# A change to a kernel

A Trainium2 kernel in raw Bass for eight cores. Each change is traced through the code before it is run; then its result is given, and at the end why.

## The inputs

From the reference program:

~~~python
D_MODEL = 2048
BATCH = 8
SEQ = 2048
DEPTH = 1
DEC_BATCH = 16
DEC_SEQ = 2048
PAST_LEN = 128
D_MIX = 2048
ATTN_HEADS = 8
ATTN_KV_HEADS = 2
ATTN_HEAD_DIM = 128
ATTN_WIDTH = ATTN_HEADS * ATTN_HEAD_DIM
KV_WIDTH = ATTN_KV_HEADS * ATTN_HEAD_DIM
MLSTM_HEADS = 4
MLSTM_QK_DIM = 128
MLSTM_V_DIM = 256
MLSTM_QK_WIDTH = MLSTM_HEADS * MLSTM_QK_DIM
MLSTM_WIDTH = MLSTM_HEADS * MLSTM_V_DIM
N_GATE_COLS = 4 * MLSTM_HEADS
GRID_W = 64
ROPE_THETA = 10000.0
Q_BLOCK = 128
CHUNK = 128
EPS = 1e-6
IN_SPLITS = (ATTN_WIDTH, KV_WIDTH, KV_WIDTH, ATTN_WIDTH,
             MLSTM_QK_WIDTH, MLSTM_QK_WIDTH, MLSTM_WIDTH, MLSTM_WIDTH, MLSTM_WIDTH,
             N_GATE_COLS)
D_IN_PROJ = ATTN_WIDTH + 2 * KV_WIDTH + ATTN_WIDTH + 2 * MLSTM_QK_WIDTH + 3 * MLSTM_WIDTH + N_GATE_COLS
kernel_name = "hymba_attn_mlstm_bidir_encoder"
def setup_inputs(seed: int = 0) -> dict:
    key = jax.random.key(seed)
    ks = jax.random.split(key, 9)
    x_prompt = jax.random.normal(ks[0], (BATCH, SEQ, D_MODEL), jnp.float32)
    x_sample = jax.random.normal(ks[1], (DEC_BATCH, DEC_SEQ, D_MODEL), jnp.float32)
    norm_g = 1.0 + 0.02 * jax.random.normal(ks[2], (DEPTH, D_MODEL), jnp.float32)
    w_in = jax.random.normal(ks[3], (DEPTH, D_MODEL, D_IN_PROJ), jnp.float32) * (D_MODEL ** -0.5)
    fb = jnp.linspace(3.0, 6.0, MLSTM_HEADS, dtype=jnp.float32)
    zb = jnp.zeros((MLSTM_HEADS,), jnp.float32)
    gate_base = jnp.concatenate([zb, fb, zb, fb])
    b_gates = gate_base[None, :] + 0.1 * jax.random.normal(ks[4], (DEPTH, N_GATE_COLS), jnp.float32)
    q_norm_g = 1.0 + 0.02 * jax.random.normal(ks[5], (DEPTH, ATTN_HEAD_DIM), jnp.float32)
    k_norm_g = 1.0 + 0.02 * jax.random.normal(ks[6], (DEPTH, ATTN_HEAD_DIM), jnp.float32)
    mlstm_norm_g = 1.0 + 0.02 * jax.random.normal(ks[7], (DEPTH, MLSTM_WIDTH), jnp.float32)
    w_out = jax.random.normal(ks[8], (DEPTH, D_MIX, D_MODEL), jnp.float32) * (D_MIX ** -0.5)
    return {"x_prompt": x_prompt, "x_sample": x_sample, "norm_g": norm_g, "w_in": w_in,
            "b_gates": b_gates, "q_norm_g": q_norm_g, "k_norm_g": k_norm_g,
            "mlstm_norm_g": mlstm_norm_g, "w_out": w_out}
~~~

## The kernel

This version passes the check below. Parts that the changes do not touch are left out, as marked.

~~~python
import numpy as np
from contextlib import ExitStack
import ml_dtypes
import concourse.bass as bass
import concourse.mybir as mybir
from concourse.bass_utils import run_bass_kernel_spmd
F32 = mybir.dt.float32
BF16 = mybir.dt.bfloat16
ALU = mybir.AluOpType
AF = mybir.ActivationFunctionType
AX = mybir.AxisListType
D = 2048
SEQ = 2048
NT = SEQ // 128
KC = D // 128
# ... lines 16 to 33 left out
    for nm, (src, cols) in W_TILES.items():
# ... lines 35 to 68 left out
def build_program(nseq=SEQ_PER_CORE):
    nc = bass.Bass("TRN2", target_bir_lowering=False)
    def din(name, shape, dt=F32):
        return nc.dram_tensor(name, shape, dt, kind="ExternalInput").ap()
# ... lines 73 to 78 stand in the diff
    k_norm_g = din("k_norm_g", [1, 128])
    mlstm_norm_g = din("mlstm_norm_g", [128, 8])
    c_bf = din("c_bf", [128, 384], BF16)
    c_f32 = din("c_f32", [128, 4, 128])
    c_col = din("c_col", [128, 1])
# ... lines 84 to 90 stand in the diff
            return es.enter_context(nc.sbuf_tensor(name, shape, dt))
        def sem(name):
            return es.enter_context(nc.semaphore(name))
        hT = sb("hT", [128, NT, KC, 128], BF16)
        mixT = sb("mixT", [128, KC, SEQ], BF16)
# ... lines 96 to 99 left out
        gcol = sb("gcol", [128, KC], F32)
# ... lines 101 to 104 left out
        eXl = sb("g_eXl", [128, NT, 8], F32)
        thr = sb("g_thr", [128, NT, 8], F32)
# ... lines 107 to 112 stand in the diff
        nhalf = ccol[:, 0:1]
        def bank(i):
            return PP[i // 2][:, 512 * (i % 2):512 * (i % 2) + 512]
        def bankb(i):
            return PP[i // 2].bitcast(BF16)[:, 1024 * (i % 2):1024 * (i % 2) + 1024]
        def csl(c):
            return slice(c * 128, (c + 1) * 128)
        mixflat = mixT[:, :, :].rearrange("p k t -> p (k t)")
        arflat = arena[:, :]
        def carve(region, off, shape, dt):
            n = int(np.prod(shape[1:]))
            nb = n * (4 if dt == F32 else 2)
            base, size = (arflat, ARENA) if region == 'ar' else (mixflat, 65536)
            assert off % 4 == 0 and off + nb <= size, (region, off, nb)
            v = base[:, off // 2:(off + nb) // 2]
            if dt == F32:
                v = v.bitcast(F32)
            if len(shape) == 3:
                v = v.rearrange("p (a b) -> p a b", a=shape[1])
            return v
        xin = [carve('ar', 8192 * i, [128, D], F32) for i in range(3)] + [carve('mx', 8192 * i, [128, D], F32) for i in range(2)]
# ... lines 134 to 140 stand in the diff
        NPT = 6
        PT = [carve('ar', o, [128, 1024], BF16) for o in (0, 2048, 4096, 6144, 24576, 26624)]
# ... lines 143 to 149 stand in the diff
        t2 = [carve('mx', 24576 + 1536 * i, [128, 3, 128], F32) for i in range(2)]
        tab = [carve('ar', 38912 + 1024 * i, [128, 2, 128], F32) for i in range(2)]
        qr = [carve('mx', 29696 + 768 * i, [128, 3, 128], BF16) for i in range(4)]
        spair = [PP[0], PP[1]]
# ... lines 154 to 168 left out
        ob = [carve('ar', 23552 + 512 * i, [128, 256], BF16) for i in range(2)]
        soz = [carve('ar', 24576 + 2048 * i, [128, 512], F32) for i in range(2)]
# ... lines 171 to 177 stand in the diff
        w_first = [sem("w_first%d" % i) for i in range(4)]
# ... lines 179 to 198 stand in the diff
            return 64 * s + 16 * p + T + 1
        def vz(s, p, T):
            return 64 * s + 16 * p + T + 1
        def vt(s, t):
# ... lines 203 to 212 stand in the diff
            return 64 * s + 16 * h + c + 1
# ... lines 214 to 249 left out
        def nheads(p):
            return 3 if p % 2 == 0 else 2
# ... lines 252 to 294 left out
        for s_ in range(nseq):
# ... lines 296 to 299 left out
        def at(s, t, kind):
            return [(p, T, b) for k, p, T, b in ready.get((s, t), []) if k == kind]
        def zt(s, p, T):
            return zp[T] if early(s, p, T) else zb[T % 8]
        def where(t):
            p, r = divmod(t, 64)
            n, j = divmod(r, 8)
            return p, n % 2, n // 2, j
# ... lines 308 to 319 stand in the diff
            ring = {6: None, 7: None}
# ... lines 321 to 331 left out
            def q_unit(s, p, T, b):
                nh = nheads(p)
                ncol = 512 if nh == 3 else 256
                W = wslot(qname(p), s)
                if T == 0 and s + p > 0:
                    pe.wait_ge(weights_in(qname(p), s), vw(qname(p), s))
                if p == 0:
# ... lines 339 to 345 stand in the diff
                for kc in range(KC):
                    if s + p + T == 0 and kc % 4 == 0:
                        pe.wait_ge(w_first[kc // 4], 16)
# ... lines 349 to 352 left out
            def z_unit(s, p, T, b, half=0):
                W = wslot('Z%d' % p, s)
# ... lines 355 to 404 left out
            def scores(s, t):
                p, hh, qb, j = where(t)
                if t >= 2:
# ... lines 408 to 419 stand in the diff
                pe.wait_ge(a_ex, vt(s, t))
                if t % 128 == 0:
                    pe.wait_ge(g_two, 2 * s + t // 128 + 1)
                for k in range(2):
# ... lines 424 to 428 left out
                    for u in range(2):
                        for e in range(2):
                            qi = 2 * k + e
# ... lines 432 to 591 left out
            def outputs(s, h):
                W = wslot('OZ%d' % h, s)
                pe.wait_ge(weights_in('OZ%d' % h, s), vw('OZ%d' % h, s))
                for c in range(NT):
# ... lines 596 to 607 left out
                    for kc in range(KC):
# ... lines 609 to 613 left out
                        if c >= 2 and kc == (11 if c == 2 else 3):
                            out_transpose(s, h, c - 2)
# ... lines 616 to 621 stand in the diff
                    W = wslot('OUT%d' % nb, s)
# ... lines 623 to 630 stand in the diff
                        pe.wait_ge(d_y, 64 * s + k - 3)
# ... lines 632 to 641 stand in the diff
                attention(s)
# ... lines 643 to 646 left out
        def scalar_program():
            def x_square(s, T, src, junk):
                b = T % 2
                if s == 0:
                    act.wait_ge(ld_x[T % 5], 16 * (T // 5 + 1))
                    if T >= 3:
# ... lines 653 to 666 stand in the diff
            def x_scale(s, T, src, dst):
                b = T % 2
                act.wait_ge(g_rs, vp(s, T))
                act.wait_ge(a_ss, vp(s, T))
                act.activation(dst[:, 0:1024], src[:, 0:1024], AF.Copy, scale=st[:, 4 + b:5 + b]).then_inc(a_xs, 1)
            def q_square(s, p, T, b):
                nh = nheads(p)
                pv = bank(b)
                c_ss = 8 + 4 * (T % 2)
                act.wait_ge(d_xg, vq(s, p, T))
                if vq(s, p, T) > 2:
                    act.wait_ge(d_rq, vq(s, p, T) - 2)
                if p == 0 and T >= 4:
# ... lines 680 to 689 stand in the diff
                    a = act.copy(vx[p // 2][:, T, 0:128], pv[:, 384:512])
                a.then_inc(a_qs, 1)
            def z_tanh(s, p, T, b):
                act.wait_ge(p_z, vz(s, p, T))
# ... lines 694 to 749 left out
            def attention(s):
                lf, tA = gt["lf"].rearrange("p t c -> p (t c)"), gt["tA"].rearrange("p t c -> p (t c)")
                for t in range(-1, 257):
# ... lines 753 to 774 left out
                    if t == GT + 32:
                        act.wait_ge(d_g, vg(s, 32))
                        act.activation(thr[:, :, :].rearrange("p t c -> p (t c)"), tA, AF.Exp, scale=-1.0).then_inc(a_g, 1)
# ... lines 778 to 788 stand in the diff
                    act.wait_ge(p_qk, 32 * s + 8 * h + 2 * (3 - tb) + 1)
                    act.activation(qTm[:, 512 * tb:512 * tb + 512], bank(1), AF.Copy, scale=128.0 ** -0.5).then_inc(a_mq, 1)
                    for c in range(4 * tb + 3, 4 * tb - 1, -1):
                        i = 15 - c
                        b = (6, 7, 2, 3)[i % 4]
# ... lines 794 to 808 stand in the diff
                        act.wait_ge(d_so, vh(s, h, c - 1))
                        if c >= 3:
                            act.wait_ge(p_ot, vh(s, h, c - 3))
                        act.activation(ob[i], soz[i][:, 0:256], AF.Square, accum_out=st[:, 64 + i:65 + i]).then_inc(a_os, 1)
                    if c < NT:
                        i = c % 2
                        act.wait_ge(d_hr, vh(s, h, c))
# ... lines 816 to 838 left out
        def vector_program():
# ... lines 840 to 845 left out
            def x_scale(s, T, src, dst):
                b = T % 2
                dve.wait_ge(g_rs, vp(s, T))
                dve.wait_ge(a_ss, vp(s, T))
                dve.tensor_scalar(dst[:, 1024:2048], src[:, 1024:2048], st[:, 4 + b:5 + b], None, ALU.mult).then_inc(d_xs, 1)
# ... lines 851 to 864 left out
            def q_cos(s, p, T):
                nh, r = nheads(p), T % 2
# ... lines 867 to 872 left out
            def q_sum(s, p, T):
                nh, r = nheads(p), T % 2
# ... lines 875 to 880 left out
                dve.wait_ge(d_t1, vq(s, p, T))
                dve.tensor_tensor(t1[r][:, 0:nh, :], t1[r][:, 0:nh, :], t2[r][:, 0:nh, :], ALU.add).then_inc(d_ta, 1)
            def q_evict(s, T):
                tp = bankb(2)[:, 0:384].rearrange("p (h e) -> p h e", h=3)
# ... lines 885 to 890 stand in the diff
            def early_gate(T):
                dve.wait_ge(a_th, vz(0, 0, T + 1))
                dve.scalar_tensor_tensor(zpair[T // 2], zpair[T // 2], 1.0, bank(6 + T // 2 % 2), ALU.add, ALU.mult).then_inc(d_z, 2)
# ... lines 894 to 918 left out
            def block_end(s, b):
# ... lines 920 to 927 stand in the diff
                        dve.reciprocal(den[0], acc[0][:, :, 128:129].rearrange("p q e -> p (q e)")).then_inc(d_r4, 1)
                        dve.wait_ge(d_r4, vb(s, b))
                    else:
                        dve.wait_ge(p_pv, vt(s, 8 * b + 7))
# ... lines 932 to 938 stand in the diff
                    else:
                        v.then_inc(d_n5, 1)
            def gate_steps(s, t):
# ... lines 942 to 995 left out
                elif t == GT + 29:
                    dve.wait_ge(a_g, 5 * s + 3)
                    dve.tensor_tensor(tA, gi, bb, ALU.subtract).then_inc(d_g, 1)
                    dve.wait_ge(d_g, vg(s, 29))
                    dve.tensor_tensor(tA, tA, Mx, ALU.subtract).then_inc(d_g, 1)
                elif t == GT + 31:
                    dve.wait_ge(a_g, 5 * s + 4)
# ... lines 1003 to 1009 stand in the diff
# ... lines 1010 to 1012 left out
                            if kind == 'A':
                                q_gain(s, pw, T, b)
                                q_cos(s, pw, T)
                                q_sum(s, pw, T)
# ... lines 1017 to 1022 stand in the diff
                    for p, T, b in at(s, t - 1, 'A'):
# ... lines 1024 to 1032 left out
            def state_b(s, h, c):
                pd = bank(5)[:, 0:257]
# ... lines 1035 to 1041 stand in the diff
                else:
                    dve.wait_ge(g_csb, vst(s, h, c + 1))
                    dve.wait_ge(d_ub, vst(s, h, c + 1))
                    dve.scalar_tensor_tensor(Ub, Ub, lam[:, c, 4 + h:5 + h], pd, ALU.mult, ALU.add).then_inc(d_ub, 1)
            def masks(s, h, c, src):
                for d in range(2):
                    v = dve.scalar_tensor_tensor(Pm[c % 2][d], src, eX[:, c, 4 * d + h:4 * d + h + 1], maskb[d], ALU.mult, ALU.mult)
                v.then_inc(d_pm, 1)
            def pre_var(s, h, tb, place):
# ... lines 1051 to 1060 stand in the diff
                    dve.tensor_copy(kTm[:, 512 * tb:512 * tb + 512], bank(0)).then_inc(d_mk, 1)
                    for c in range(4 * tb + 3, 4 * tb - 1, -1):
# ... lines 1063 to 1074 left out
                        v.then_inc(d_kx, 1)
                        if c + 2 < NT:
# ... lines 1077 to 1088 stand in the diff
                if 60 * s + 15 * h + c > 0:
# ... lines 1090 to 1095 left out
            def outputs(s, h):
                for c in range(NT + 1):
# ... lines 1098 to 1110 left out
                    if c < NT:
# ... lines 1112 to 1114 left out
                        den = pNd[:, :, 256:257].rearrange("p d e -> p (d e)")
# ... lines 1116 to 1128 left out
                    if c < NT:
                        i = c % 2
                        dve.wait_ge(a_h, vh(s, h, c))
                        dve.wait_ge(d_hr, vh(s, h, c))
                        dve.scalar_tensor_tensor(hA[i], PP[i][:, 512:768], st[:, 61 + 12 * i:62 + 12 * i], hA[i], ALU.mult, ALU.add).then_inc(d_h, 1)
                    if c > 0:
# ... lines 1135 to 1140 stand in the diff
                for k in range(64):
                    b = k % 4
                    dve.wait_ge(p_o, 64 * s + k + 1)
                    dve.wait_ge(ld_res[b], 16 * (16 * s + k // 4 + 1))
# ... lines 1145 to 1156 stand in the diff
                attention(s)
# ... lines 1158 to 1161 left out
        def gpsimd_program():
# ... lines 1163 to 1172 stand in the diff
                pool.wait_ge(d_xg, vq(s, p, T))
# ... lines 1174 to 1178 left out
            def q_root(s, p, T):
                nh, r = nheads(p), T % 2
# ... lines 1181 to 1263 left out
            def states(s, h):
# ... lines 1265 to 1276 left out
                for i in range(NT):
# ... lines 1278 to 1282 left out
                    if i % 4 == 2 and pre(s, h, tb, 1) is not None:
# ... lines 1284 to 1290 stand in the diff
                    saved('QKV%d' % h)
                    load('QKV%d' % (h + 1))
                for c in range(NT + 1):
# ... lines 1294 to 1298 left out
                    if c > 0:
# ... lines 1300 to 1305 stand in the diff
            pool.memset(vx[0][:, :, 128:129], 2.0).then_inc(g_two, 1)
            pool.wait_ge(c_a, 32)
            for s in range(nseq):
# ... lines 1309 to 1312 left out
                attention(s)
# ... lines 1314 to 1319 stand in the diff
                    sp.wait_ge(a_xs, vp(0, T - 5))
                    sp.wait_ge(d_xs, vp(0, T - 5))
                sp.dma_start(out=xin[T % 5], in_=x[0, csl(T), :]).then_inc(ld_x[T % 5], 16)
            def rope_load(s, p, T):
                if p == 4:
                    return
                if 16 * p + T >= 2:
                    pp, TT = divmod(16 * p + T - 2, 16)
                    sp.wait_ge(d_t1, vq(s, pp, TT))
                    sp.wait_ge(g_t2, vq(s, pp, TT))
# ... lines 1330 to 1342 stand in the diff
            def save(nm):
# ... lines 1344 to 1373 left out
                    rope_after(s, 0, T)
# ... lines 1375 to 1406 stand in the diff
                        sp.wait_ge(p_sc, vt(s, 191))
# ... lines 1408 to 1419 stand in the diff
                    pre_load(s, 1)
                if s > 0:
                    if h == 0:
                        sp.wait_ge(p_z, vz(s, 3, 15))
                    else:
                        sp.wait_ge(p_oz, vh(s, h - 1, 15))
                    load('OZ%d' % h, s)
# ... lines 1427 to 1434 stand in the diff
                if h == 3:
# ... lines 1436 to 1440 left out
                elif s > 0:
                    sp.wait_ge(p_v, vh(s, h, 15))
# ... lines 1443 to 1454 stand in the diff
            def project(s):
                sp.wait_ge(p_oz, vh(s, 3, 15))
                sp.wait_ge(wp_['OUT1'], 64)
# ... lines 1458 to 1466 stand in the diff
                    nb, T = divmod(k, NT)
                    if T == 0 and nb in (1, 2):
                        sp.wait_ge(p_o, 64 * s + k)
                        sp.wait_ge(wp_['OUT%d' % (nb + 1)], 64)
                        load('OUT%d' % (nb + 1), s)
                    if k == 48 and s + 1 < nseq:
                        sp.wait_ge(p_o, 64 * s + 48)
                        load('AB0', s + 1)
                    if s + 1 < nseq and k == 4:
                        sp.wait_ge(g_csf, vu(s, 3, 14))
                        sp.dma_start(out=tab[0], in_=c_rope[0]).then_inc(ld_rope[0], 16)
                        sp.dma_start(out=tab[1], in_=c_rope[1]).then_inc(ld_rope[1], 16)
                    sp.wait_ge(d_y, 64 * s + k + 1)
                    sp.dma_start(out=y[s, csl(T), 512 * nb:512 * nb + 512], in_=ysb[k % 4]).then_inc(st_y[k % 4], 16)
                    if k + 4 < 64:
                        res_load(s, k + 4)
# ... lines 1483 to 1499 left out
    return np.ascontiguousarray(np.asarray(a, dtype=np.float32))
def host_inputs(norm_g, w_in, b_gates, q_norm_g, k_norm_g, mlstm_norm_g, w_out):
    shared = dict(host_consts())
    shared.update(weight_tiles(_as_np(w_in)[0], _as_np(w_out)[0]))
    shared.update({
        "norm_g": np.ascontiguousarray(_as_np(norm_g).reshape(KC, 128).T), "b_gates": _as_np(b_gates).reshape(1, 16),
        "q_norm_g": _as_np(q_norm_g).reshape(1, 128), "k_norm_g": _as_np(k_norm_g).reshape(1, 128),
# ... lines 1507 to 1512 stand in the diff
    seqs = [x_prompt[i] for i in range(x_prompt.shape[0])] + [x_sample[i] for i in range(x_sample.shape[0])]
# ... lines 1514 to 1518 left out
    in_maps = []
# ... lines 1520 to 1525 stand in the diff
    nb = x_prompt.shape[0]
    return (np.ascontiguousarray(ys[:nb]).astype(np.float32), np.ascontiguousarray(ys[nb:]).astype(np.float32))
~~~

## The check

Each version is built for the chip and then run in the instruction-level simulator with its race detector on. The run must end, and the outputs must be finite and agree with the reference within bounds. A version can fail by a data race, a semaphore race, a deadlock, NaN or inf, wrong values, a read of memory that it has not written, or a refusal by the build. The simulator fills memory that was never written with NaN and refuses most reads of bytes that still belong to an earlier tile. The race detector takes semaphore waits and drains, with what follows from them, as order. Queue order serves between TensorE's matmuls and transposes, except in the row-tile case below; on another engine it does not order a compute instruction's write after an earlier compute instruction's read, whatever the distance. It also counts as data races, when nothing orders them, two engines on one PSUM bank and 32-partition quadrant, reads included; two matmuls from different row tiles of one tiling mode into one bank and quadrant; and two Pool instructions in which different Q7 cores both read or both write the same 16 partitions, the cores being counted from each operand's start partition. A wait on an engine's compute instruction covers its earlier compute instructions. Most reads of SBUF or PSUM bytes last written under another tensor's name are refused, padding included.

## Change 1, to the kernel above

~~~diff
--- before.py
+++ after.py
@@ -73,6 +73,7 @@
     x = din("x", [nseq, SEQ, D])
     wcols = {nm: sum(c1 - c0 for c0, c1 in cols) for nm, (src, cols) in W_TILES.items()}
     wsrc = {nm: din("w_" + nm, [128, KC, n]) for nm, n in wcols.items()}
+    xt = din("xt", [max(nseq - 1, 1), NT, 128, KC, 128])
     norm_g = din("norm_g", [128, KC])
     b_gates = din("b_gates", [1, 16])
     q_norm_g = din("q_norm_g", [1, 128])
@@ -84,7 +85,6 @@
     c_rope = din("c_rope", [NT, 128, 2, 128])
     y = nc.dram_tensor("y", [nseq, SEQ, D], F32, kind="ExternalOutput").ap()
     wd = {nm: nc.dram_tensor("wd_" + nm, [128, KC, n], BF16, kind="Internal").ap() for nm, n in wcols.items() if nm != 'G'}
-    xnd = nc.dram_tensor("xnd", [SEQ, D], BF16, kind="Internal").ap()
     with ExitStack() as es:
         pe, act, dve, pool, sp = nc.tensor, nc.scalar, nc.vector, nc.gpsimd, nc.sync
         def sb(name, shape, dt):
@@ -107,6 +107,7 @@
         lam = sb("g_lam", [128, NT, 8], F32)
         st = sb("stats", [128, 96], F32)
         gmcol = sb("gmcol", [128, 8], F32)
+        rs = sb("rs", [128, NT], F32)
         PP = [es.enter_context(nc.psum_tensor("PP%d" % i, [128, 1024], F32)) for i in range(4)]
         identb = cb[:, 0:128]
         maskb = [cb[:, 128:256], cb[:, 256:384]]
@@ -134,7 +135,8 @@
         xn0 = [carve('ar', 24576 + 4096 * i, [128, D], BF16) for i in range(2)] + [carve('mx', 16384, [128, D], BF16)]
         PA = PP[2].bitcast(BF16).rearrange("p (k e) -> p k e", k=KC)
         xf = [carve('mx', 49152 + 8192 * i, [128, D], F32) for i in range(2)]
-        xnm = [carve('ar', 23552 + 4096 * i, [128, D], BF16) for i in range(2)]
+        ones = carve('ar', 36864, [128, 128], F32)
+        diagr = [carve('ar', 37376 + 512 * i, [128, 128], F32) for i in range(2)]
         qT = [carve('mx', 32768 + 8192 * i, [128, 2, SEQ], BF16) for i in range(2)]
         kT = [carve('mx', 49152 + 4096 * i, [128, SEQ], BF16) for i in range(2)]
         vx = [carve(*o, [128, NT, 129], BF16) for o in (('mx', 57344), ('ar', 8192))]
@@ -143,7 +145,10 @@
         zb = [carve('ar', 12352 + 1024 * i, [128, 256], F32) for i in range(8)]
         zp = [carve('mx', o + 1024 * i, [128, 256], F32) for o in (20480, 53248) for i in range(4)]
         zpair = [carve('mx', o, [128, 512], F32) for o in (20480, 22528, 53248, 55296)]
-        obf = [carve('ar', o, [128, 4, 128], BF16) for o in (28672, 29696, 22528, 23552)]
+        obf = [carve('ar', o, [128, 4, 128], BF16) for o in (28672, 29696)]
+        obt = [carve('ar', o, [128, 512], BF16) for o in (22528, 23552)]
+        qblk = [carve('mx', 61472, [128, 1024], BF16), carve('ar', 30720, [128, 1024], BF16)]
+        kblk = [carve('mx', 63520, [128, 512], BF16), carve('ar', 20544, [128, 512], BF16)]
         acc = [bank(4).rearrange("p (q e) -> p q e", q=2), bank(5).rearrange("p (q e) -> p q e", q=2)]
         xg = [carve('ar', 32768 + 1536 * i, [128, 3, 128], F32) for i in range(2)]
         t1 = [carve('ar', 35840 + 1536 * i, [128, 3, 128], F32) for i in range(2)]
@@ -171,7 +176,7 @@
         hA = [carve('ar', 28672 + 1024 * i, [128, 256], F32) for i in range(2)]
         Uf = carve('ar', 39936, [128, 257], F32)
         Ub = carve('ar', 22016, [128, 257], F32)
-        xres = [carve('ar', 30720 + 2048 * i, [128, 512], F32) for i in range(4)]
+        xres = [carve('ar', 8192 + 2048 * i, [128, 512], F32) for i in range(4)]
         ysb = [carve('ar', 2048 * i, [128, 512], F32) for i in range(4)]
         wp_ = {nm: sem("wp_" + nm) for nm in wcols}
         w_ = {nm: sem("w_" + nm) for nm in wcols if nm != 'G'}
@@ -179,20 +184,20 @@
         c_a, c_g, c_b, c_f = sem("c_a"), sem("c_g"), sem("c_b"), sem("c_f")
         ld_x = [sem("ld_x%d" % i) for i in range(5)]
         ld_xf = [sem("ld_xf%d" % i) for i in range(2)]
-        st_xn, ld_hT = [sem("st_xn%d" % i) for i in range(2)], [sem("ld_hT%d" % i) for i in range(4)]
+        ld_hT = [sem("ld_hT%d" % i) for i in range(4)]
         ld_rope = [sem("ld_rope%d" % i) for i in range(2)]
         ld_qx = [sem("ld_qx%d" % i) for i in range(4)]
-        ld_mx = [sem("ld_mx%d" % i) for i in range(4)]
+        ld_mx = [sem("ld_mx%d" % i) for i in range(2)]
         ld_res = [sem("ld_res%d" % i) for i in range(4)]
         st_y = [sem("st_y%d" % i) for i in range(4)]
-        p_xt, p_q, p_qx, p_z, p_sc, p_pv, p_pa, p_g = (sem("p_" + n) for n in ("xt", "q", "qx", "z", "sc", "pv", "pa", "g"))
+        p_xt, p_q, p_qx, p_z, p_sc, p_pv, p_pa, p_g, p_rb = (sem("p_" + n) for n in ("xt", "q", "qx", "z", "sc", "pv", "pa", "g", "rb"))
         p_qk, p_c0, p_v, p_kx, p_st, p_fr, p_nu, p_oz, p_ot, p_o = (sem("p_" + n) for n in ("qk", "c0", "v", "kx", "st", "fr", "nu", "oz", "ot", "o"))
         a_ss, a_xs, a_qs, a_th, a_ex, a_g, a_mq, a_v, a_h, a_oz, a_os, a_mx = (
             sem("a_" + n) for n in ("ss", "xs", "qs", "th", "ex", "g", "mq", "v", "h", "oz", "os", "mx"))
-        d_rl, d_xs, d_hT, d_xg, d_t1, d_rq, d_ta, d_qx, d_z, d_r4, d_n4, d_r5, d_n5 = (
-            sem("d_" + n) for n in ("rl", "xs", "hT", "xg", "t1", "rq", "ta", "qx", "z", "r4", "n4", "r5", "n5"))
-        d_g, d_mk, d_kx, d_ub, d_pm, d_uf, d_mx, d_dn, d_hr, d_h, d_so, d_sz, d_rm, d_ob, d_y, d_hX, d_w = (
-            sem("d_" + n) for n in ("g", "mk", "kx", "ub", "pm", "uf", "mx", "dn", "hr", "h", "so", "sz", "rm", "ob", "y", "hX", "w"))
+        d_rl, d_xs, d_hT, d_xg, d_t1, d_rq, d_ta, d_qx, d_qb, d_mb, d_z, d_r4, d_n4, d_r5, d_n5 = (
+            sem("d_" + n) for n in ("rl", "xs", "hT", "xg", "t1", "rq", "ta", "qx", "qb", "mb", "z", "r4", "n4", "r5", "n5"))
+        d_g, d_mk, d_kx, d_ub, d_pm, d_uf, d_mx, d_dn, d_hr, d_h, d_so, d_sz, d_rm, d_ob, d_y, d_hX, d_dg, d_w = (
+            sem("d_" + n) for n in ("g", "mk", "kx", "ub", "pm", "uf", "mx", "dn", "hr", "h", "so", "sz", "rm", "ob", "y", "hX", "dg", "w"))
         g_rs, g_t2, g_rq, g_qr, g_two, g_one, g_csb, g_csf, g_rm, g_w = (
             sem("g_" + n) for n in ("rs", "t2", "rq", "qr", "two", "one", "csb", "csf", "rm", "w"))
         def vq(s, p, T):
@@ -203,10 +208,16 @@
             return 256 * s + t + 1
         def vb(s, b):
             return 32 * s + b + 1
-        def vqx(s, p, T):
-            done = sum(16 * (3 if pp % 2 == 0 else 2) * (4 if (ss, pp) < (s, p) else T // 4 + 1)
-                       for ss in range(s + 1) for pp in (1, 2, 3) if (ss, pp) <= (s, p))
-            return done
+        def vqb(s, p, T):
+            return 48 * s + 16 * (p - 1) + T + 1
+        def vqx(s, p):
+            return 1024 * s + (256, 768, 1024)[p - 1]
+        def vmx(s, b):
+            return 256 * (16 * s + b // 2 + 1)
+        def group(s, p, G):
+            return 12 * s + 4 * (p - 1) + G
+        def by_tile(block, i):
+            return block.rearrange("p (i q b) -> p i q b", i=4, q=4)[:, :, i, :]
         def vrope(s, p, T):
             return 16 * (32 * s + 8 * p + T // 2 + 1)
         def vh(s, h, c):
@@ -308,12 +319,15 @@
         def block_of(t):
             return t // 8 - 1 if t % 8 == 0 and t >= 8 else None
         G1, G2, G3, GT = 205, 209, 213, 192
+        SPREAD = {(T + 3 if T < 8 else T + 13 if T < 12 else T + 17): T for T in range(NT)}
         def pre(s, h, tb, place):
             if s + 1 >= nseq or h == 3:
                 return None
             order = ([(3, 0), (2, 0), (2, 1), (1, 0), (0, 0)], [(3, 0), (2, 0), (2, 1), (1, 0), (1, 1), (0, 0)],
                      [(3, 0), (3, 1), (2, 0), (1, 0), (0, 0)])[h]
             return (0, 5, 11)[h] + order.index((tb, place)) if (tb, place) in order else None
+        def vhx(s, G, kc):
+            return 64 * s + 16 * G + kc + 1
         def vp(s, T):
             return 16 * s + T + 1
         def tensor_program():
@@ -339,7 +353,7 @@
                     if s == 0:
                         pe.wait_ge(d_hT, 2 * T + 2)
                     elif T == 0:
-                        pe.wait_ge(d_hX, 16 * s)
+                        pe.wait_ge(d_hX, 64 * s)
                         pe.wait_ge(d_y, 64 * s)
                     if T >= 3:
                         pe.wait_ge(a_qs, vq(s, 0, T - 3))
@@ -408,12 +422,17 @@
                     pe.wait_ge(a_ex, vt(s, t - 2))
                 if t % 64 == 0 and p == 0:
                     pe.wait_ge(d_qx, 16 * s + 16)
-                elif p > 0 and hh == 0:
-                    for T in sorted(set((range(4 * qb, 4 * qb + 4) if j == 0 else ())) | set((2 * j, 2 * j + 1) if qb == 0 else ())):
-                        pe.wait_ge(ld_qx[T % 4], vqx(s, p, T))
+                elif p > 0 and hh == 0 and j == 0:
+                    pe.wait_ge(ld_qx[qb], vqx(s, p))
+                elif p == 2 and hh == 0 and qb == 0 and j % 2 == 0:
+                    pe.wait_ge(ld_qx[j // 2], vqx(s, p))
                 for u in range(2):
-                    m = pe.matmul(spair[t % 2][:, 512 * u:512 * u + 512], kT[p // 2][:, csl(2 * j + u)],
-                                  qT[p % 2][:, hh, 512 * qb:512 * qb + 512], start=True, stop=True)
+                    C = 2 * j + u
+                    keys = kT[p // 2][:, csl(C)] if p < 2 else by_tile(kT[1][:, 512 * (C // 4):512 * (C // 4) + 512], C % 4)
+                    quer = qT[p % 2][:, hh, 512 * qb:512 * qb + 512]
+                    if p > 0:
+                        quer = quer.rearrange("p (i q b) -> p q i b", i=4, q=4)
+                    m = pe.matmul(spair[t % 2][:, 512 * u:512 * u + 512], keys, quer, start=True, stop=True)
                 m.then_inc(p_sc, 1)
             def values(s, t):
                 p, hh, qb, j = where(t)
@@ -616,6 +635,14 @@
                     m.then_inc(p_oz, 1)
                     if c == 0:
                         numer(s, h, 0)
+            def spread(s, T):
+                G = T // 4
+                pe.wait_ge(d_dg, 16 * s + T + 1)
+                if T == 4:
+                    pe.wait_ge(a_mx, vh(s, 3, 15))
+                elif T % 4 == 0 and G >= 2:
+                    pe.wait_ge(d_hX, vhx(s, G - 2, KC - 1))
+                pe.matmul(bank(4 + G % 2)[:, csl(T % 4)], ones, diagr[T % 2], start=True, stop=True).then_inc(p_rb, 1)
             def project(s):
                 for k in range(64):
                     nb, T = divmod(k, NT)
@@ -623,8 +650,8 @@
                     if T == 0:
                         pe.wait_ge(weights_in('OUT%d' % nb, s), vw('OUT%d' % nb, s))
                     if k == 0:
-                        for i in range(4):
-                            pe.wait_ge(ld_mx[i], 128 * (s + 1))
+                        for i in range(2):
+                            pe.wait_ge(ld_mx[i], vmx(s, 30 + i))
                     if nb == 0:
                         pe.wait_ge(a_mx, vh(s, 3, T))
                     if k >= 4:
@@ -632,10 +659,13 @@
                     else:
                         pe.wait_ge(d_h, vh(s, 3, 15))
                     for kc in range(KC):
-                        m = pe.matmul(bank(k % 4), mixT[:, kc, csl(T)], W[:, kc, :], start=(kc == 0), stop=(kc == KC - 1))
+                        rows = by_tile(mixT[:, kc, 512 * (T // 4):512 * (T // 4) + 512], T % 4) if kc < 8 else mixT[:, kc, csl(T)]
+                        m = pe.matmul(bank(k % 4), rows, W[:, kc, :], start=(kc == 0), stop=(kc == KC - 1))
                     m.then_inc(p_o, 1)
                     if k < 2:
                         out_transpose(s, 3, 14 + k)
+                    if s + 1 < nseq and k in SPREAD:
+                        spread(s, SPREAD[k])
             for s in range(nseq):
                 ring[6] = ring[7] = None
                 first_pass(s)
@@ -653,14 +683,6 @@
                         act.wait_ge(p_xt, 2 * (T - 2))
                 else:
                     act.wait_ge(ld_xf[1 - b], 16 * (8 * (s - 1) + T // 2 + 1))
-                    if T > 1:
-                        act.wait_ge(st_xn[1 - b], 16 * (8 * (s - 1) + T // 2))
-                    elif T == 0:
-                        act.wait_ge(ld_mx[0], 128 * s)
-                        act.wait_ge(ld_mx[1], 128 * s)
-                        act.wait_ge(p_pv, vt(s - 1, 251))
-                    else:
-                        act.wait_ge(ld_mx[3], 128 * s)
                 if vp(s, T) > 2:
                     act.wait_ge(d_rl, vp(s, T) - 2)
                 act.activation(junk, src, AF.Square, accum_out=st[:, b:b + 1]).then_inc(a_ss, 1)
@@ -680,10 +702,8 @@
                     act.wait_ge(p_qx, 16 * s + T - 3)
                 elif p == 1 and T < 4:
                     act.wait_ge(p_qx, 16 * s + T + 13)
-                elif p > 0 and T >= 4:
-                    act.wait_ge(ld_qx[T % 4], vqx(s, p, T - 4))
-                elif p > 1:
-                    act.wait_ge(ld_qx[T % 4], vqx(s, p - 1, T + 12))
+                elif p > 0 and 48 * s + 16 * (p - 1) + T >= 4:
+                    act.wait_ge(d_qb, vqb(s, p, T) - 4)
                 for h in range(nh):
                     a = act.activation(qr[T % 4][:, h, :], pv[:, csl(h)], AF.Square, accum_out=st[:, c_ss + h:c_ss + h + 1])
                 if nh == 3:
@@ -778,11 +798,7 @@
             def pre_square(s, h, tb, place):
                 T = pre(s, h, tb, place)
                 if T is not None:
-                    x_square(s + 1, T, xf[1 - T % 2], xnm[1 - T % 2])
-            def pre_scale(s, h, tb, place):
-                T = pre(s, h, tb, place)
-                if T is not None:
-                    x_scale(s + 1, T, xf[1 - T % 2], xnm[1 - T % 2])
+                    x_square(s + 1, T, xf[1 - T % 2], xf[1 - T % 2])
             def states(s, h):
                 for tb in (3, 2, 1, 0):
                     pre_square(s, h, tb, 0)
@@ -794,15 +810,8 @@
                         act.wait_ge(p_v, vh(s, h, i))
                         act.copy(vext[:, c, 0:256], bank(b)[:, 0:256]).then_inc(a_v, 1)
                         if i % 4 == 1:
-                            pre_scale(s, h, tb, 0)
                             pre_square(s, h, tb, 1)
-                        if i % 4 == 3:
-                            pre_scale(s, h, tb, 1)
             def outputs(s, h):
-                if s + 1 < nseq and h < 3:
-                    for i in range(2):
-                        act.wait_ge(st_xn[i], 16 * (8 * s + ((2, 3), (5, 6), (8, 8))[h][i]))
-                act.wait_ge(ld_mx[3], 128 * (s + 1))
                 for c in range(NT + 2):
                     if 1 <= c <= NT:
                         i = (c - 1) % 2
@@ -885,6 +894,28 @@
                 dve.wait_ge(p_qx, 16 * s + T + 1)
                 dve.tensor_copy(qT[0][:, :, csl(T)], tp[:, 0:2, :])
                 dve.tensor_copy(kT[0][:, csl(T)], tp[:, 2, :]).then_inc(d_qx, 1)
+            def q_block(s, p, T):
+                n = group(s, p, T // 4)
+                i, r = n % 2, T % 4
+                dve.wait_ge(g_qr, vq(s, p, T))
+                if r == 0 and n >= 2:
+                    s_, m = divmod(n - 2, 12)
+                    dve.wait_ge(ld_qx[m % 4], vqx(s_, m // 4 + 1))
+                v = dve.transpose(qblk[i].rearrange("p (a q b) -> p a q b", a=8, q=4)[:, :, r, :],
+                                  qr[r][:, 0:2, :].rearrange("p h (j b) -> p (h j) b", j=4))
+                if nheads(p) == 3:
+                    v = dve.transpose(kblk[i].rearrange("p (a q b) -> p a q b", a=4, q=4)[:, :, r, :],
+                                      qr[r][:, 2, :].rearrange("p (j b) -> p j b", j=4))
+                v.then_inc(d_qb, 1)
+            def mix_block(s, b):
+                dve.wait_ge(d_n5, vb(s, b))
+                if 32 * s + b >= 2:
+                    s_, b_ = divmod(32 * s + b - 2, 32)
+                    dve.wait_ge(ld_mx[b % 2], vmx(s_, b_))
+                for qi in range(4):
+                    v = dve.transpose(obt[b % 2].rearrange("p (j q b) -> p j q b", j=4, q=4)[:, :, qi, :],
+                                      obf[b % 2][:, qi, :].rearrange("p (j b) -> p j b", j=4))
+                v.then_inc(d_mb, 1)
             def z_gate(s, p, T, b):
                 dve.wait_ge(a_th, vz(s, p, T))
                 dve.scalar_tensor_tensor(zt(s, p, T), zt(s, p, T), 1.0, bank(b)[:, 0:256], ALU.add, ALU.mult).then_inc(d_z, 1)
@@ -920,8 +951,8 @@
                 p, hh, qb, _ = where(8 * b)
                 den = [st[:, 84 + 4 * (b % 2) + 2 * k:86 + 4 * (b % 2) + 2 * k] for k in range(2)]
                 dve.wait_ge(d_z, vz(s, p, 4 * qb + 3))
-                if 8 * s + b // 4 > 0:
-                    dve.wait_ge(ld_mx[b % 4], 16 * (8 * s + b // 4))
+                if 32 * s + b >= 2:
+                    dve.wait_ge(d_mb, vb(s, b) - 2)
                 for k in range(2):
                     if k == 0:
                         dve.wait_ge(p_pa, vb(s, b))
@@ -932,7 +963,7 @@
                         dve.reciprocal(den[1], acc[1][:, :, 128:129].rearrange("p q e -> p (q e)")).then_inc(d_r5, 1)
                         dve.wait_ge(d_r5, vb(s, b))
                     for e in range(2):
-                        v = dve.scalar_tensor_tensor(obf[b % 4][:, 2 * k + e, :], acc[k][:, e, 0:128], den[k][:, e:e + 1],
+                        v = dve.scalar_tensor_tensor(obf[b % 2][:, 2 * k + e, :], acc[k][:, e, 0:128], den[k][:, e:e + 1],
                                                      zt(s, p, 4 * qb + 2 * k + e)[:, 128 * hh:128 * hh + 128], ALU.mult, ALU.mult)
                     if k == 0:
                         v.then_inc(d_n4, 1)
@@ -1003,7 +1034,7 @@
                     dve.tensor_tensor(eXl[:, :, :], eX[:, :, :], lam[:, :, :], ALU.mult).then_inc(d_g, 1)
                     dve.tensor_tensor(tA, bb, Mx, ALU.add).then_inc(d_g, 1)
             def attention(s):
-                for t in range(-1, 258):
+                for t in range(-1, 259):
                     if t == -1:
                         for u, (kind, pw, T) in enumerate(units(s, 0)[:lead(s, 0)]):
                             b = unit_bank(s, 0, u)
@@ -1017,6 +1048,11 @@
                             else:
                                 z_gate(s, pw, T, b)
                         continue
+                    for p, T, b in at(s, -1 if t == 0 else t - 3, 'A'):
+                        if t != 2:
+                            q_block(s, p, T)
+                    if block_of(t - 2) is not None:
+                        mix_block(s, block_of(t - 2))
                     for p, T, b in at(s, t - 2, 'A'):
                         if t - 2 >= 0:
                             q_sum(s, p, T)
@@ -1035,7 +1071,7 @@
                 dve.wait_ge(p_st, vst(s, h, c))
                 if c == NT - 1:
                     if h == 0:
-                        dve.wait_ge(ld_mx[2], 128 * (s + 1))
+                        dve.wait_ge(ld_mx[0], vmx(s, 30))
                     if s + h > 0:
                         dve.wait_ge(g_csb, vst(s, h, c) - 1)
                     dve.tensor_copy(Ub, pd).then_inc(d_ub, 1)
@@ -1051,10 +1087,6 @@
                 T = pre(s, h, tb, place)
                 if T is not None:
                     x_var(s + 1, T)
-            def pre_scale(s, h, tb, place):
-                T = pre(s, h, tb, place)
-                if T is not None:
-                    x_scale(s + 1, T, xf[1 - T % 2], xnm[1 - T % 2])
             def states(s, h):
                 for tb in (3, 2, 1, 0):
                     dve.wait_ge(p_qk, 32 * s + 8 * h + 2 * (3 - tb) + 2)
@@ -1077,12 +1109,8 @@
                             state_b(s, h, c + 2)
                         if i % 4 == 0:
                             pre_var(s, h, tb, 0)
-                        if i % 4 == 1:
-                            pre_scale(s, h, tb, 0)
                         if i % 4 == 2:
                             pre_var(s, h, tb, 1)
-                        if i % 4 == 3:
-                            pre_scale(s, h, tb, 1)
                 state_b(s, h, 1)
             def state_f(s, h, c):
                 pd = bank(4)[:, 128:385]
@@ -1135,6 +1163,8 @@
                         i = (c - 1) % 2
                         dve.wait_ge(g_rm, vh(s, h, c - 1))
                         dve.wait_ge(d_sz, vh(s, h, c - 1))
+                        if h == 0 and c == 1:
+                            dve.wait_ge(ld_mx[1], vmx(s, 31))
                         dve.scalar_tensor_tensor(ob[i], soz[i][:, 0:256], st[:, 68 + i:69 + i], soz[i][:, 256:512],
                                                  ALU.mult, ALU.mult).then_inc(d_ob, 1)
             def project(s):
@@ -1145,12 +1175,24 @@
                     if 16 * s + k // 4 > 0:
                         dve.wait_ge(st_y[b], 16 * (16 * s + k // 4))
                     dve.tensor_tensor(ysb[b], bank(b), xres[b], ALU.add).then_inc(d_y, 1)
-                    if s + 1 < nseq and k >= 8 and (k - 8) % 3 == 0 and k < 8 + 3 * KC:
-                        kc = (k - 8) // 3
-                        if kc == 0:
-                            for i in range(4):
-                                dve.wait_ge(ld_hT[i], 64 * (s + 1))
-                        dve.tensor_scalar(hT[:, :, kc, :], hT[:, :, kc, :], gcol[:, kc:kc + 1], None, ALU.mult).then_inc(d_hX, 1)
+                    if s + 1 < nseq:
+                        if k == 0:
+                            dve.memset(ones, 1.0)
+                        if k + 1 in SPREAD:
+                            T = SPREAD[k + 1]
+                            dve.wait_ge(g_rs, vp(s + 1, T))
+                            if T >= 2:
+                                dve.wait_ge(p_rb, 16 * s + T - 1)
+                            dve.tensor_scalar(diagr[T % 2], identb, rs[:, T:T + 1], None, ALU.mult).then_inc(d_dg, 1)
+                        if 12 <= k < 44:
+                            G, kc = (k - 12) // 8, 2 * ((k - 12) % 8)
+                            if kc == 0:
+                                dve.wait_ge(p_rb, 16 * s + 4 * G + 4)
+                                dve.wait_ge(ld_hT[G], 64 * (s + 1))
+                            for e in range(2):
+                                part = hT[:, 4 * G:4 * G + 4, kc + e, :]
+                                dve.scalar_tensor_tensor(part, part, gcol[:, kc + e:kc + e + 1], bank(4 + G % 2).rearrange("p (q e) -> p q e", q=4),
+                                                         ALU.mult, ALU.mult).then_inc(d_hX, 1)
             dve.memset(st[:, 81:82], 0.0).then_inc(d_w, 1)
             for s in range(nseq):
                 first_pass(s)
@@ -1163,10 +1205,13 @@
             def x_root(s, T):
                 b = T % 2
                 pool.wait_ge(d_rl, vp(s, T))
-                if vp(s, T) > 2:
-                    pool.wait_ge(a_xs, vp(s, T) - 2)
-                    pool.wait_ge(d_xs, vp(s, T) - 2)
-                pool.tensor_tensor(st[:, 4 + b:5 + b], st[:, 2 + b:3 + b], nhalf, ALU.pow).then_inc(g_rs, 1)
+                if s > 0:
+                    pool.tensor_tensor(rs[:, T:T + 1], st[:, 2 + b:3 + b], nhalf, ALU.pow).then_inc(g_rs, 1)
+                else:
+                    if T >= 2:
+                        pool.wait_ge(a_xs, vp(0, T) - 2)
+                        pool.wait_ge(d_xs, vp(0, T) - 2)
+                    pool.tensor_tensor(st[:, 4 + b:5 + b], st[:, 2 + b:3 + b], nhalf, ALU.pow).then_inc(g_rs, 1)
             def q_sin(s, p, T):
                 nh, r = nheads(p), T % 2
                 xrot = xg[r][:, 0:nh, :].rearrange("p h (r f e) -> p (h r) f e", r=2, f=2)[:, :, ::-1, :]
@@ -1284,7 +1329,7 @@
                         x_root(s + 1, pre(s, h, tb, 1))
                 keep_state_b(s, h, 1)
             def outputs(s, h):
-                pool.wait_ge(ld_mx[2], 128 * (s + 1))
+                pool.wait_ge(ld_mx[0], vmx(s, 30))
                 pool.wait_ge(g_csb, vst(s, h, 1))
                 if s == 0 and h < 3:
                     pool.wait_ge(p_v, vh(0, h, 15))
@@ -1300,6 +1345,11 @@
                         i = (c - 1) % 2
                         pool.wait_ge(d_rm, vh(s, h, c - 1))
                         pool.tensor_tensor(st[:, 68 + i:69 + i], st[:, 66 + i:67 + i], nhalf, ALU.pow).then_inc(g_rm, 1)
+            def project(s):
+                if s + 1 < nseq:
+                    pool.wait_ge(p_oz, vh(s, 3, 15))
+                    for T in range(NT):
+                        pool.dma_start(out=hT[:, T, :, :], in_=xt[s, T]).then_inc(ld_hT[T // 4], 16)
             for k in range(4):
                 pool.dma_start(out=wslot('AB0', 0)[:, 4 * k:4 * k + 4, :], in_=wsrc['AB0'][:, 4 * k:4 * k + 4, :]).then_inc(w_first[k], 16)
             pool.memset(Wg[:, :, :], 0.0).then_inc(g_w, 1)
@@ -1314,6 +1364,7 @@
                 for h in range(4):
                     states(s, h)
                     outputs(s, h)
+                project(s)
         def sync_program():
             def x_load(T):
                 if T >= 5:
@@ -1330,13 +1381,16 @@
                 sp.dma_start(out=tab[T % 2], in_=c_rope[T]).then_inc(ld_rope[T % 2], 16)
             def rope_after(s, p, T):
                 rope_load(s, p + (T + 2) // 16, (T + 2) % 16)
-            def q_turn(s, p, T):
-                nh = nheads(p)
-                cs = csl(T)
-                sp.wait_ge(g_qr, vq(s, p, T))
-                outs = [qT[p % 2][:, 0, cs], qT[p % 2][:, 1, cs], kT[p // 2][:, cs]][:nh]
-                for h, o in enumerate(outs):
-                    sp.dma_start(out=o, in_=qr[T % 4][:, h, :], transpose=True).then_inc(ld_qx[T % 4], 16)
+            def q_turn(s, p, G):
+                n = group(s, p, G) % 2
+                sp.wait_ge(d_qb, vqb(s, p, 4 * G + 3))
+                for i in range(4):
+                    for j in range(4):
+                        rows, cols = slice(32 * j, 32 * j + 32), slice(512 * G + 128 * i, 512 * G + 128 * i + 128)
+                        sp.dma_start(out=qT[p % 2][rows, :, cols], in_=qblk[n].rearrange("p (h j c) -> p h j c", h=2, j=4)[32 * i:32 * i + 32, :, j, :]).then_inc(
+                            ld_qx[G], 16)
+                        if nheads(p) == 3:
+                            sp.dma_start(out=kT[p // 2][rows, cols], in_=kblk[n][32 * i:32 * i + 32, 128 * j:128 * j + 128]).then_inc(ld_qx[G], 16)
             def load(nm, s):
                 for k in pieces(nm):
                     sp.dma_start(out=wslot(nm, s)[:, k, :], in_=wd[nm][:, k, :]).then_inc(w_[nm], 16)
@@ -1375,32 +1429,34 @@
             def pre_load(s, T):
                 if T == 0:
                     sp.wait_ge(p_pv, vt(s, 127))
+                    for G in range(4):
+                        sp.wait_ge(ld_qx[G], vqx(s, 3))
                 elif T == 1:
                     sp.wait_ge(p_pv, vt(s, 255))
                 elif T < NT:
-                    sp.wait_ge(a_xs, vp(s + 1, T - 2))
-                    sp.wait_ge(d_xs, vp(s + 1, T - 2))
+                    sp.wait_ge(a_ss, vp(s + 1, T - 2))
                 if T < NT:
                     sp.dma_start(out=xf[1 - T % 2], in_=x[s + 1, csl(T), :]).then_inc(ld_xf[1 - T % 2], 16)
             def mix_turn(s, b):
                 p, hh, qb, _ = where(8 * b)
-                sp.wait_ge(d_n5, vb(s, b))
-                sp.dma_start(out=mixT[:, 2 * p + hh, 512 * qb:512 * qb + 512].rearrange("p (q e) -> p q e", q=4),
-                             in_=obf[b % 4].rearrange("p q e -> p (q e)"), transpose=True).then_inc(ld_mx[b % 4], 16)
+                sp.wait_ge(d_mb, vb(s, b))
+                for i in range(4):
+                    for j in range(4):
+                        sp.dma_start(out=mixT[32 * j:32 * j + 32, 2 * p + hh, 512 * qb + 128 * i:512 * qb + 128 * i + 128],
+                                     in_=obt[b % 2][32 * i:32 * i + 32, 128 * j:128 * j + 128]).then_inc(ld_mx[b % 2], 16)
             def attention(s):
                 for t in range(-1, 260):
                     if t == -1:
                         for kind, pw, T in units(s, 0)[:lead(s, 0)]:
                             if kind == 'A':
                                 rope_after(s, pw, T)
-                                q_turn(s, pw, T)
                         continue
                     for p, T, b in at(s, t - 2, 'A'):
                         if t - 2 >= 0:
                             rope_after(s, p, T)
-                    for p, T, b in at(s, t - 3, 'A'):
-                        if t - 3 >= 0:
-                            q_turn(s, p, T)
+                    for p, T, b in at(s, -1 if t == 1 else t - 4, 'A'):
+                        if t != 3 and T % 4 == 3:
+                            q_turn(s, p, T // 4)
                     if block_of(t - 3) is not None:
                         mix_turn(s, block_of(t - 3))
                     if t == 192:
@@ -1408,12 +1464,9 @@
                         sp.dma_start(out=cfT, in_=c_f32[:]).then_inc(c_f, 16)
                     if t == 200 and s + 1 < nseq:
                         pre_load(s, 0)
-            def pre_store(s, h, tb, place):
+            def pre_next(s, h, tb, place):
                 T = pre(s, h, tb, place)
                 if T is not None:
-                    sp.wait_ge(a_xs, vp(s + 1, T))
-                    sp.wait_ge(d_xs, vp(s + 1, T))
-                    sp.dma_start(out=xnd[csl(T), :], in_=xnm[1 - T % 2]).then_inc(st_xn[1 - T % 2], 16)
                     pre_load(s, T + 2)
             def states(s, h):
                 if h == 0 and s + 1 < nseq:
@@ -1427,8 +1480,8 @@
                 elif h > 0:
                     save('QKV%d' % h)
                 for tb in (3, 2, 1, 0):
-                    pre_store(s, h, tb, 0)
-                    pre_store(s, h, tb, 1)
+                    pre_next(s, h, tb, 0)
+                    pre_next(s, h, tb, 1)
                     if s == 0 and h == 0 and tb == 2:
                         save('OZ0')
             def outputs(s, h):
@@ -1443,12 +1496,6 @@
                     load('QKV%d' % (h + 1), s)
                 if s == 0 and h > 0:
                     save('OZ%d' % h)
-                if h == 3 and s + 1 < nseq:
-                    for i in range(2):
-                        sp.wait_ge(st_xn[i], 128 * (s + 1))
-                    for T in range(NT):
-                        sp.wait_ge(p_oz, vh(s, 3, T))
-                        sp.dma_start(out=hT[:, T, :, :], in_=xnd[csl(T), :], transpose=True).then_inc(ld_hT[T % 4], 16)
             def res_load(s, k):
                 nb, T = divmod(k, NT)
                 sp.dma_start(out=xres[k % 4], in_=x[s, csl(T), 512 * nb:512 * nb + 512]).then_inc(ld_res[k % 4], 16)
@@ -1458,9 +1505,7 @@
                 if s == 0 and nseq > 1:
                     sp.wait_ge(w_['OZ3'], 64)
                 load('OUT1', s)
-                sp.wait_ge(d_h, vh(s, 3, 15))
                 sp.wait_ge(p_nu, vh(s, 3, 15))
-                sp.wait_ge(d_so, vh(s, 3, 15))
                 for k in range(4):
                     res_load(s, k)
                 for k in range(64):
@@ -1507,6 +1552,9 @@
         "mlstm_norm_g": np.ascontiguousarray(_as_np(mlstm_norm_g).reshape(8, 128).T),
     })
     return shared
+def x_turned(x):
+    n = max(x.shape[0] - 1, 1)
+    return np.ascontiguousarray(x[-n:].reshape(n, NT, 128, KC, 128).transpose(0, 1, 4, 3, 2))
 def kernel(x_prompt, x_sample, norm_g, w_in, b_gates, q_norm_g, k_norm_g, mlstm_norm_g, w_out):
     x_prompt = np.asarray(x_prompt)
     x_sample = np.asarray(x_sample)
@@ -1520,6 +1568,7 @@
     for c in range(N_CORES):
         m = dict(shared)
         m["x"] = np.ascontiguousarray(np.stack(seqs[c * SEQ_PER_CORE:(c + 1) * SEQ_PER_CORE]).astype(np.float32))
+        m["xt"] = x_turned(m["x"])
         in_maps.append(m)
     res = run_bass_kernel_spmd(nc, in_maps, core_ids=list(range(N_CORES)))
     ys = np.concatenate([np.asarray(res.results[c]["y"]) for c in range(N_CORES)], axis=0)
~~~

### Trace

**Step 1. Hunks in order.**
- `xt` input added, `xnd` removed, `rs` [128,16] added.
- `xnm` removed. `ones` at ar 36864 and `diagr` at 37376/37888 added.
- `obf` cut from four to two (28672, 29696). `obt` added at 22528/23552. `qblk`/`kblk` added at mx 61472/63520 and ar 30720/20544.
- `xres` moves from ar 30720 to 8192.
- `ld_mx` drops from 4 to 2 semaphores, `st_xn` goes, and `p_rb`, `d_qb`, `d_mb`, `d_dg` arrive. New counts are `vqb`, `vqx`, `vmx`, `vhx`.
- PE: query and key views, the `ld_qx` waits, `spread` into banks 4/5, blocked `mixT` rows.
- ACT: `x_square` loses its `st_xn`/`ld_mx`/`p_pv` waits, `q_square` waits `d_qb`, `pre_scale` goes, and `outputs` loses its `st_xn` and `ld_mx[3]` waits.
- DVE: `q_block`, `mix_block` and the diagonal are added, the hT scaling changes, `pre_scale` goes, and a `ld_mx[1]` wait appears in `outputs`.
- Pool: `x_root` writes `rs`, and `project` loads hT with a cast.
- SP: 32-row block DMAs replace the transposing DMAs, and the `xnd` store/load goes.
- Host: `x_turned`.

**Step 2. xt and hT.** `x[-n:]` with three sequences gives x[1:], so `xt[s]` is sequence s+1. The transpose (0,1,4,3,2) gives [n,NT,dim,KC,token], which matches `hT[:, T, :, :]`. The F32 to BF16 cast is issued from Pool, where the Trainium skill's DMA page puts casting DMAs. Each `ld_hT[G]` receives 4×16=64, and DVE waits `64 * (s + 1)`. The overwrite of hT is held by `pool.wait_ge(p_oz, vh(s, 3, 15))`. Closed.

**Step 3. spread.** ones.T @ diag(rs) puts rs[token] in every row, and `diagr` is identb × rs. T=0 runs at k=3; its diagonal is made at DVE k=2. T=8 at k=21 waits `vhx(s,0,15)` = 64s+16, given at DVE k=19. T=12 at k=29 waits 64s+32, given at k=27. G=3 is scaled at k=36..43, so 64 increments match the first pass's `64 * s`. Does `diagr[0]` get rewritten under a matmul? T=2 waits `p_rb` 16s+1, which is spread 0. The unsignalled `memset(ones)` is covered because PE waits a later DVE increment. No cycle is found.

**Step 4. Query blocks.** DVE transposes 32×32 blocks: qblk[32i+x, a, r, b] holds token 32i+b of tile r, dim 32j+x. The DMA puts it in row 32j+x, column 512G+128i+32q+b. The token is 128q+32i+b. The view "(i q b) -> p q i b" restores token order, and `by_tile` picks q = C%4. Counts per `ld_qx[G]` are 256, then 512 more with keys, then 256, which is (256, 768, 1024). Keys of group j//2 are awaited at each even j. The rewrite of `qblk` waits on group n−2. `qr` reuse waits `vqb - 4`. Closed.

**Step 5. qblk[0] under xf[1].** xf[1] spans mx 57344..65536 and covers qblk[0]/kblk[0]. `pre_load(s, 0)` waits all four `ld_qx[G]` at `vqx(s, 3)`. Could SP issue the last pass-3 group after t=200 and hang there? The `ready` table is left out. Pass-3 outputs overwrite t2 and qr in mixT rows 6 and 7 from about t=203, so the units appear to end earlier. Not shown to fail.

**Step 6. Removed x_scale for s>0.** The in-place square writes xf, and the next load waits `a_ss` of T−2, which covers both. DVE's `x_scale` had also waited `g_rs`; whether `x_var` itself waits for Pool's read of st[:,2+b] is in lines left out. No finding rests on it.

**Step 7. xres at 8192..16384.** SP still waits `p_nu` and `p_oz` at vh(s,3,15). The mLSTM tenants there are in lines left out. The next sequence's vx[1] and zb writes follow PE's `d_y 64*s`. No fault shows.

**Step 8. obt against the mLSTM buffers.** obt[0] is ar 22528..23552. Ub is 22016..23044, so it overlaps. `state_b` waits `ld_mx[0], vmx(s, 30)` before its first copy into Ub, and Pool `outputs` waits the same. b=30 is the last even block, so this overlap is ordered.

obt[1] is 23552..24576. ob[0] is 23552..24064 and ob[1] is 24064..24576, so both lie inside obt[1]. Its last readers are the 16 DMAs of `mix_turn(s, 31)`, which increment `ld_mx[1]` to 256*(16s+16) = vmx(s,31).

Who writes ob first? ACT, in `outputs(s, 0)` at c=1: `act.wait_ge(d_so, vh(s, h, c - 1))`, then `act.activation(ob[i], soz[i][:, 0:256], AF.Square, ...)` with `a_os`. For c=1 the `p_ot` wait is skipped (`c >= 3`). The old ACT code had `act.wait_ge(ld_mx[3], 128 * (s + 1))` before the loop, guarding old obf[3] at the same 23552. That line is deleted and nothing replaces it on ACT.

**Step 9. Does the new DVE wait cover it?** `dve.wait_ge(ld_mx[1], vmx(s, 31))` stands after `dve.wait_ge(g_rm, vh(s, h, 0))`. g_rm comes from Pool after d_rm, the mean of the sum that ACT's square accumulates into st[:,64]. So the DVE wait passes only after ACT has already written ob[0]. It orders DVE's write of ob[0], not ACT's.

Is there another route? `mix_block(s, 31)` waits only for block 29. PE's wait on `ld_mx[1]` is in `project`, later still. `state_b` and Pool wait only `ld_mx[0]`. ACT's former `ld_mx` waits in `x_square` are removed too. Later SP loads (weights, xf) do complete before ACT gets here, but the DMA page says completion is not FIFO per issuing engine. A left-out line naming `ld_mx[1]` at the old counts would not mean block 31.

For s=0, h=0, the write of ob[0] by ACT and the read of obt[1] by block 31's DMAs therefore have no order. ob[1] at c=2 can follow DVE's wait through later semaphores; ob[0] cannot.

**Step 10. Remaining places.** `project` on PE waits both `ld_mx` at their full counts, and the `by_tile` rows match the mixT column order. `mix_block` rewrites obt only after block b−2's DMAs, and `obf` reuse waits `d_mb` of b−2. ACT writes hA over obf only after its wait on `d_hr`, which DVE's reciprocal raises after `mix_block(s, 31)` has read obf.

**Step 11. Weighing.** In time, block 31's DMAs end long before the mLSTM outputs, so values would come out right and nothing hangs. The detector counts order, by semaphore waits and drains and what follows from them, not time, and ACT's first write of ob[0] has none against those DMA reads, on every schedule and in every sequence. The forecast is a data race on ar 23552..24064. What remains uncertain is the left-out lines.

Verdict before the run: it fails with a data race (chance of passing: 21 in 100).

### Result

The version was refused by the build.

~~~text
AssertionError: matmul: the stationary operand (lhsT) lowers to [[32768, 128], [128, 4], [1, 32]], which must be a [K, M] pattern with exactly one free dimension (got 3 dims including the partition dim); slice or rearrange lhsT so its free dims merge (the compiler back end: "RHS AP can only have one free dimension")
  line 1537, in build_program: tensor_program()
  line 672, in tensor_program: attention(s)
  line 505, in attention: scores(s, t + 1)
  line 435, in scores: m = pe.matmul(spair[t % 2][:, 512 * u:512 * u + 512], keys, quer, start=True, stop=True)
~~~

## Trying a fix

The message says that `lhsT` may have one free dimension, and `keys` has two: [128, 4] and [1, 32]. They come from the change's `by_tile(kT[1]..., C % 4)` in `scores`, which takes four runs of 32 columns, 128 apart. Pass 1 gave the permuted `quer` as moving operand before this and was accepted, so only the stationary side is at fault. `project` makes the same slip with `rows` from `mixT`. A repair can leave each tile's 128 tokens adjacent. Block i, run q belongs at column 128q + 32i, which is `by_tile(..., i)` of the group, so the key and mix DMAs can store there and the matmuls read `csl`. Separately, steps 8 and 9 traced no wait on `ld_mx[1]` that orders ACT's first `ob[0]` write after block 31's reads of `obt[1]`; the patch adds one to ACT.

~~~diff
--- before.py
+++ after.py
@@ -429,5 +429,5 @@
                 for u in range(2):
                     C = 2 * j + u
-                    keys = kT[p // 2][:, csl(C)] if p < 2 else by_tile(kT[1][:, 512 * (C // 4):512 * (C // 4) + 512], C % 4)
+                    keys = kT[p // 2][:, csl(C)]
                     quer = qT[p % 2][:, hh, 512 * qb:512 * qb + 512]
                     if p > 0:
@@ -660,6 +660,5 @@
                         pe.wait_ge(d_h, vh(s, 3, 15))
                     for kc in range(KC):
-                        rows = by_tile(mixT[:, kc, 512 * (T // 4):512 * (T // 4) + 512], T % 4) if kc < 8 else mixT[:, kc, csl(T)]
-                        m = pe.matmul(bank(k % 4), rows, W[:, kc, :], start=(kc == 0), stop=(kc == KC - 1))
+                        m = pe.matmul(bank(k % 4), mixT[:, kc, csl(T)], W[:, kc, :], start=(kc == 0), stop=(kc == KC - 1))
                     m.then_inc(p_o, 1)
                     if k < 2:
@@ -813,4 +812,5 @@
                             pre_square(s, h, tb, 1)
             def outputs(s, h):
+                act.wait_ge(ld_mx[1], vmx(s, 31))
                 for c in range(NT + 2):
                     if 1 <= c <= NT:
@@ -1391,5 +1391,6 @@
                             ld_qx[G], 16)
                         if nheads(p) == 3:
-                            sp.dma_start(out=kT[p // 2][rows, cols], in_=kblk[n][32 * i:32 * i + 32, 128 * j:128 * j + 128]).then_inc(ld_qx[G], 16)
+                            sp.dma_start(out=by_tile(kT[p // 2][rows, 512 * G:512 * G + 512], i),
+                                         in_=kblk[n][32 * i:32 * i + 32, 128 * j:128 * j + 128].rearrange("p (q b) -> p q b", q=4)).then_inc(ld_qx[G], 16)
             def load(nm, s):
                 for k in pieces(nm):
@@ -1443,6 +1444,6 @@
                 for i in range(4):
                     for j in range(4):
-                        sp.dma_start(out=mixT[32 * j:32 * j + 32, 2 * p + hh, 512 * qb + 128 * i:512 * qb + 128 * i + 128],
-                                     in_=obt[b % 2][32 * i:32 * i + 32, 128 * j:128 * j + 128]).then_inc(ld_mx[b % 2], 16)
+                        sp.dma_start(out=by_tile(mixT[32 * j:32 * j + 32, 2 * p + hh, 512 * qb:512 * qb + 512], i),
+                                     in_=obt[b % 2][32 * i:32 * i + 32, 128 * j:128 * j + 128].rearrange("p (q b) -> p q b", q=4)).then_inc(ld_mx[b % 2], 16)
             def attention(s):
                 for t in range(-1, 260):
~~~

Both stationary operands become plain 128-column slices in token order, and no DMA count changes, so `vqx` and `vmx` hold. Block 31's DMAs are issued before the mLSTM part, so the new ACT wait orders ACT's first `ob[0]` write after them without a cycle. The risk lies behind the refusal: the build stopped in `tensor_program`, so the strided DVE transposes, the block DMAs and the remaining buffer reuse are untried. Passing is somewhat likelier than not. Chance of passing: 60 in 100.

The patched version passed the check.

The pass confirms that the block DMAs may store each tile's 128 tokens adjacent, and that both matmuls accept plain `csl` slices. The patch cures the refusal; the patched version was not run on a chip. It keeps the 32-row block DMAs, but key and mix rows are now written in runs of 32 columns instead of 128. The ACT wait also stands for h of 1 to 3, where it is already met. No run tested it alone, so the race stays unproven.

## Why change 1 failed

The rule that decides the case comes from the message: the stationary operand has one free dimension. Two free dimensions merge only where the outer step equals the inner count times the inner step. Here that would be 32·1 = 32, while the outer step is 128, because the other three tiles lie between. Before the change `scores` and `project` passed `csl` slices, whose 128 columns are adjacent, and the transposing DMAs stored the columns in that order.

The trace in hindsight. Step 4 closed on the view that "restores token order" and on `by_tile` picking q = C%4, and step 10 on "the `by_tile` rows match the mixT column order". Both checked which token each column holds. Neither wrote out the steps and counts of the view as a stationary operand. The printed `by_tile` and the argument order of `pe.matmul` show those; the one-dimension rule itself comes from the message. Step 11 therefore ranked a race first where no program is built.

The race of steps 8 and 9 was never reported, since no version without the ACT wait was simulated. The patched version has that wait and passed with the race detector on, which does not show whether the wait was needed. Steps 9 and 11 go further than their argument. Step 9 sets SP's later loads aside because completion is not FIFO, but within one ring a later packet's write comes after an earlier packet's read. ACT or PE waits for some of those loads before the first `ob[0]` write, so block 31's reads on the rings that such a load uses are ordered before it. Whether those rings are all the rings of block 31's DMAs was not traced.

To carry over. When a layout change makes a matmul's stationary operand a strided or split view, write out its [step, count] pairs and check that the free dims merge into one, apart from checking that the values come in the right order.
